# A change to a kernel

A Trainium2 kernel in raw Bass. Each change is traced through the code before it is run; then its result is given, and at the end why.

## The inputs

From the reference program:

~~~python
D_MODEL = 1024
BATCH = 1
SEQ = 128
DEPTH = 2
DEC_BATCH = 1
DEC_SEQ = 512
PAST_LEN = 128
GRID_W = 64
POOL_WINDOWS = (2, 4, 8, 16)
POOL_GROUP = 128
POOL_WIDTH = POOL_GROUP * len(POOL_WINDOWS)
N_HEADS = 8
QK_NOPE = 64
QK_ROPE = 32
QK_HEAD = QK_NOPE + QK_ROPE
V_HEAD = 64
Q_RANK = 384
KV_RANK = 256
ATTN_WIDTH = N_HEADS * V_HEAD
MIX_WIDTH = POOL_WIDTH + ATTN_WIDTH
IN_WIDTH = POOL_WIDTH + Q_RANK + KV_RANK + QK_ROPE
N_EXPERTS = 16
N_GROUPS = 4
EXPERTS_PER_GROUP = N_EXPERTS // N_GROUPS
TOP_K = 2
D_EXPERT = 256
ROPE_BASE = 10000.0
EPS = 1e-6
Q_BLOCK = 128
kernel_name = 'hybrid_pool_mla_moe_diffusion_step'
_drawn_inputs = setup_inputs
def setup_inputs(seed: int = 0) -> dict:
    key = jax.random.key(seed)
    ks = jax.random.split(key, 32)
    def nrm(k, shape, s):
        return jax.random.normal(k, shape, jnp.float32) * s
    def gain(k, shape):
        return 1.0 + 0.05 * jax.random.normal(k, shape, jnp.float32)
    return {
        'x_prompt': nrm(ks[0], (BATCH, SEQ, D_MODEL), 1.0),
        'x_sample': nrm(ks[1], (DEC_BATCH, DEC_SEQ, D_MODEL), 1.0),
        'cache_ckv': nrm(ks[2], (DEC_BATCH, DEPTH, PAST_LEN, KV_RANK), 1.0),
        'cache_krope': nrm(ks[3], (DEC_BATCH, DEPTH, PAST_LEN, QK_ROPE), 1.0),
        'c': nrm(ks[4], (DEC_BATCH, D_MODEL), 1.0),
        'c_ctx': nrm(ks[5], (D_MODEL,), 1.0),
        'ada_w': nrm(ks[6], (DEPTH, D_MODEL, 6 * D_MODEL), 0.5 * D_MODEL ** -0.5),
        'ada_b': nrm(ks[7], (DEPTH, 6 * D_MODEL), 0.02),
        'norm1_g': gain(ks[8], (DEPTH, D_MODEL)),
        'norm2_g': gain(ks[9], (DEPTH, D_MODEL)),
        'w_in': nrm(ks[10], (DEPTH, D_MODEL, IN_WIDTH), D_MODEL ** -0.5),
        'pool_w': nrm(ks[11], (DEPTH, len(POOL_WINDOWS), POOL_GROUP, POOL_GROUP), POOL_GROUP ** -0.5),
        'pool_scale': gain(ks[12], (DEPTH, POOL_WIDTH)),
        'q_a_norm_g': gain(ks[13], (DEPTH, Q_RANK)),
        'w_uq': nrm(ks[14], (DEPTH, Q_RANK, N_HEADS * QK_HEAD), Q_RANK ** -0.5),
        'kv_a_norm_g': gain(ks[15], (DEPTH, KV_RANK)),
        'w_ukv': nrm(ks[16], (DEPTH, KV_RANK, N_HEADS * (QK_NOPE + V_HEAD)), KV_RANK ** -0.5),
        'q_norm_g': gain(ks[17], (DEPTH, QK_HEAD)),
        'k_norm_g': gain(ks[18], (DEPTH, QK_HEAD)),
        'w_out': nrm(ks[19], (DEPTH, MIX_WIDTH, D_MODEL), MIX_WIDTH ** -0.5),
        'router_w': nrm(ks[20], (D_MODEL, N_EXPERTS), D_MODEL ** -0.5),
        'router_b': nrm(ks[21], (N_EXPERTS,), 0.01),
        'w_gate': nrm(ks[22], (DEPTH, N_EXPERTS, D_MODEL, D_EXPERT), D_MODEL ** -0.5),
        'w_up': nrm(ks[23], (DEPTH, N_EXPERTS, D_MODEL, D_EXPERT), D_MODEL ** -0.5),
        'w_down': nrm(ks[24], (DEPTH, N_EXPERTS, D_EXPERT, D_MODEL), D_EXPERT ** -0.5),
    }
def setup_inputs(seed=0):
    import zlib
    import numpy as np
    out = dict(_drawn_inputs(seed))
    spreads = {}
    factors = {'cache_ckv': 2.916,
     'cache_krope': 5.507,
     'q_a_norm_g': 6.488,
     'q_norm_g': 8.0,
     'k_norm_g': 8.0}
    for name, (base, spread) in spreads.items():
        noise = np.random.default_rng([zlib.crc32(name.encode()), seed]).standard_normal(out[name].shape)
        drawn = base * np.exp(spread * noise) if base else spread * noise
        out[name] = jnp.asarray(drawn.astype(out[name].dtype))
    for name, factor in factors.items():
        out[name] = (out[name] * factor).astype(out[name].dtype)
    return out
~~~

## The kernel

This version passes the check below. Parts that the changes do not touch are left out, as marked.

~~~python
from contextlib import ExitStack
import numpy as np
import concourse.bass as bass
from concourse import mybir
F32 = mybir.dt.float32
I32 = mybir.dt.int32
U32 = mybir.dt.uint32
ALU = mybir.AluOpType
ACT = mybir.ActivationFunctionType
AX = mybir.AxisListType
P = 128
DEPTH = 2
D = 1024
DC = D // P
SEQ, DEC = 128, 512
NT = (SEQ + DEC) // P
NTOK = NT * P
GRID_W = 64
WINDOWS = (2, 4, 8, 16)
NG = len(WINDOWS)
POOLW = NG * P
H = 8
NOPE, ROPE, VH = 64, 32, 64
# ... lines 24 to 31 left out
NKT = NT + 1
NLK = NKT - 1
CTX = NKT - 1
NPIECE = 6
HALF = 512
# ... lines 37 to 44 stand in the diff
STEPS = NT + NG
TURNS = [("h", 0)]
for s_ in range(STEPS):
    TURNS += [("h", s_ + 1)] if s_ + 1 < NT else []
    TURNS += [("low", s_)] if s_ <= NT else []
    TURNS += [("q", s_ - 3)] if 0 <= s_ - 3 < NT else []
    TURNS += [("k", s_ - 2)] if 0 <= s_ - 2 <= NT else []
TURN_AT = {name: i for i, name in enumerate(TURNS)}
NTURN = len(TURNS)
GROUPS = [(0, 0), (0, 1), (0, 2), (1, 0), (1, 1), (1, 2)]
LAYER_GROUPS = [[1, 2, 3], [4, 5]]
ADA_UNIT = 8
def constants():
    cols, at = [], {}
# ... lines 59 to 61 left out
        at[name] = (sum(c.shape[1] for c in cols), a.shape[1])
        cols.append(full)
    put("ident", np.eye(P, dtype=np.float32))
# ... lines 65 to 77 left out
    edge = np.ones((NG, 16), np.float32)
    for g, w in enumerate(WINDOWS):
# ... lines 80 to 89 left out
    put("block", np.tile(np.arange(NBLK, dtype=np.float32)[None], (P, 1)))
# ... lines 91 to 94 left out
def step_kernel(nc, x_prompt, x_sample, cache_ckv, cache_krope, c, c_ctx, ada_w, ada_b, norm1_g, norm2_g, w_in, pool_w,
                pool_scale, q_a_norm_g, w_uq, kv_a_norm_g, w_ukv, q_norm_g, k_norm_g, w_out, router_w, router_b,
                w_gate, w_up, w_down, consts, y_prompt, y_sample, new_ckv, new_krope, const_at):
    es = ExitStack()
    with es:
        def sb(name, shape, dt=F32):
            return es.enter_context(nc.sbuf_tensor(name, shape, dt))
        def sem(name):
            return es.enter_context(nc.semaphore(name))
        x = sb("x", [P, NT, D])
        actT = sb("actT", [P, DC, NTOK])
        big = sb("big", [P, 39552])
        cst = sb("cst", [P, sum(n for _, n in const_at.values())])
        part_s = sb("part_s", [P, HALF])
        bias_s = sb("bias_s", [P, HALF])
        condT = sb("condT", [P, DC, 32])
        gcol = sb("gcol", [P, DC, 2])
        scol = sb("scol", [P, DC, 2])
        gn1 = sb("gn1", [P, DC])
        ctl = sb("ctl", [P, 2], I32)
        pairs = sb("pairs", [P, 1])
        rw = sb("rw", [P, DC, NE])
        rb = sb("rb", [P, NE])
        gq = sb("gq", [P, QH])
        gk = sb("gk", [P, QH])
        pscale = sb("pscale", [P, NG])
        kr = sb("kr", [P, NKT, ROPE])
        krr = sb("krr", [P, NKT, ROPE])
        rope_t = sb("rope_t", [P, 2, ROPE])
        ss = sb("ss", [P, 2 * NT])
        rs = sb("rs", [P, 2 * NT])
        head_ss = sb("head_ss", [P, 2, 2, H])
        head_rs = sb("head_rs", [P, 2, 2, H])
        kr_ss = sb("kr_ss", [P, NKT])
        low_ss = sb("low_ss", [P, NT, 2])
        low_rs = sb("low_rs", [P, NT, 2])
# ... lines 131 to 137 stand in the diff
        gates2 = sb("gates2", [P, 2 * NT])
        idx = sb("idx", [P, NBLK], U32)
        eid = sb("eid", [P, NBLK], I32)
        def k_(name):
            a, n = const_at[name]
            return cst[:, a:a + n]
        ident = k_("ident")
# ... lines 145 to 152 left out
        def at(lo, *shape):
            return view(big, lo, shape)
# ... lines 155 to 157 left out
        wuq = at(9472, QC, H * QH)
        wukv = at(11776, KC, H * (NOPE + VH))
        pw = at(13824, NG, P)
        u = at(0, NG, PW)
        pa, pb = at(NG * PW, PW), at((NG + 1) * PW, PW)
        qT = at(14336, H, NTOK)
        kT = at(19456, H, NKT * P)
        V = at(25600, NKT, H * VH)
# ... lines 166 to 168 left out
        qn = at(31232, H, QH)
        kn = at(32000, H, QH)
# ... lines 171 to 173 left out
        cache_n, ckv_keep = at(36480, KVR), at(36736, KVR)
        rq = [at(36992 + 128 * i, H, 16) for i in range(4)]
        sq_q, sq_k, sq_kr = at(37504, H, QH), at(38272, H, NOPE), at(38784, ROPE)
        sq_cq, sq_ckv = at(38816, QR), at(39200, KVR)
# ... lines 178 to 186 stand in the diff
        rt = 26624
        sel_s = view(big, rt, (NT * EG, GE))
        sig = view(big, rt + 80, (NT * EG, GE))
        cmp4 = view(big, rt + 160, (NT * EG, GE, GE))
        eq4 = view(big, rt + 480, (NT * EG, GE, GE))
        chosen = view(big, rt + 800, (NT * EG, GE))
        rank = view(big, rt + 880, (NT * EG, GE))
        gsc = view(big, rt + 960, (NT, EG))
        gcmp = view(big, rt + 980, (NT, EG, EG))
        geq = view(big, rt + 1060, (NT, EG, EG))
        best = view(big, rt + 1140, (NT, EG))
        mask = view(big, rt + 1160, (NT, NE))
        gts = view(big, rt + 1240, (NT, NE))
        den = view(big, rt + 1320, (NT,))
        hot = view(big, rt + 1330, (2, NT, NE))
        slot1 = view(big, rt + 1490, (NT, NE))
        pick = view(big, rt + 1570, (2, NT))
        nbc = view(big, rt + 1590, (NE, 5))
        nb = view(big, rt + 1670, (NE,))
        endb = view(big, rt + 1690, (NE,))
        start = view(big, rt + 1710, (NE,))
        ecmp = view(big, rt + 1730, (NBLK, NE))
        eidf = view(big, rt + 2146, (NBLK,))
        slot_p = view(big, rt + 2180, (2 * NT,))
        slot_q = view(big, rt + 2190, (2 * NT,))
        onep = view(big, rt + 2736, (2 * NT, P))
        oneb = view(big, rt + 2736 + 2 * NT * P, (2 * NT, NBLK))
        prod = view(big, rt + 2520, (2, NT, NE))
        pcmp = view(big, rt + 2680, (NBLK // 2,))
# ... lines 216 to 224 left out
        bank = [es.enter_context(nc.psum_tensor(f"bank{i}", [P, HALF], F32)) for i in range(4, 8)]
        pair = [es.enter_context(nc.psum_tensor(f"pair{i}", [P, 2 * HALF], F32)) for i in range(2)]
        tb4, tb5, o6, a7 = bank
        kv_bank = [o6, a7]
        def in_bank(s):
            return pair[1] if s == 1 else pair[0]
        h2_rows = nc.dram_tensor("h2_rows", [NTOK, D], F32, kind="Internal").ap()
        y_rows = nc.dram_tensor("y_rows", [NSLOT, D], F32, kind="Internal").ap()
        mod_rows = nc.dram_tensor("mod_rows", [len(GROUPS), 2, 2 * D], F32, kind="Internal").ap()
        ld_cond, ld_x, ld_route = sem("ld_cond"), sem("ld_x"), sem("ld_route")
# ... lines 235 to 238 left out
        ld_wo = [sem("ld_wo0"), sem("ld_wo1")]
# ... lines 240 to 246 left out
        y_fill = sem("y_fill")
# ... lines 248 to 252 left out
        def lsem(name, count):
            per_layer[name] = (sem(name), count)
            return per_layer[name][0]
        dv, pl = sem("dve_chain"), sem("pool_chain")
        x_sq, x_rs, h_ready = (lsem(n, 2 * NT) for n in ("x_sq", "x_rs", "h_ready"))
        t_mm, t_a, t_d = (lsem(n, NTURN) for n in ("t_mm", "t_a", "t_d"))
        h2_t, h2_ta, h2_td = (lsem(n, NT) for n in ("h2_t", "h2_ta", "h2_td"))
        h_st = [lsem("h_st0", 48), lsem("h_st1", 32)]
        in_mm, in_act, in_dve = (lsem(n, NT + NG) for n in ("in_mm", "in_act", "in_dve"))
        low_sq, low_r = (lsem(n, NT) for n in ("low_sq", "low_r"))
        q_mm, q_sq, q_ss, q_rs, q_n, q_rd = (lsem(n, NT) for n in ("q_mm", "q_sq", "q_ss", "q_rs", "q_n", "q_rd"))
        kv_mm, k_sq, k_ss, k_rs, v_cp, k_n, k_rd, krr_s = (lsem(n, NT + 1) for n in (
# ... lines 265 to 273 stand in the diff
        c_hi, c_x = lsem("c_hi", NT), lsem("c_x", NT)
        by_layer = [[sem(f"{n}{l}") for n in ("b_t", "b_ta", "b_td", "b_sil", "b_act", "b_at", "b_atc", "b_ya", "b_yd",
                                              "b_st0_", "b_st1_")] for l in range(DEPTH)]
        def passed(s, l):
            return next((n for t, n in per_layer.values() if t is s), 0) * l
        ctx_of = lambda t: 0 if t == 0 else 1
        key_tile = lambda t: CTX if t == 0 else t
        KV_ORDER = [0] + [key_tile(t) for t in range(NT)]
        G_ORDER = list(reversed(range(NG)))
        block = es.enter_context(nc.Block())
        @block.sync
        def _(sp):
            L = lambda s: passed(s, l)
            l = 0
            def load_bias(gi):
# ... lines 289 to 292 left out
                for c2 in range(2):
                    sp.dma_start(bias_s[c2:P:32, :], ada_b[layer, 2048 * g:2048 * (g + 1)].rearrange("(j n) -> j n", n=HALF))\
                      .then_inc(ld_bias, 16)
            def ada_rows(gi, k):
                layer, g = GROUPS[gi]
                return ada_w[layer, k * P:(k + 1) * P, 2048 * g:2048 * (g + 1)].rearrange("p (j n) -> p j n", n=HALF)
            def load_layer(l):
                sp.dma_start(win_q[:, :, :], w_in[l, :, POOLW:INW].rearrange("(k p) n -> p k n", p=P)).then_inc(ld_win, 16)
                sp.dma_start(cache_n, cache_ckv[0, l]).then_inc(ld_small, 16)
                for dst, src in ((gqa, q_a_norm_g), (gkva, kv_a_norm_g), (gq[:, :], q_norm_g), (gk[:, :], k_norm_g)):
                    sp.dma_start(dst, src[l].rearrange("(a n) -> a n", a=1).broadcast_to([P, dst.shape[1]]))\
# ... lines 304 to 311 left out
            sp.dma_start(crow[0:8], c_ctx.rearrange("(k p) -> k p", p=P)).then_inc(ld_cond, 16)
            sp.dma_start(crow[8:16], c.rearrange("b (k p) -> (b k) p", p=P)).then_inc(ld_cond, 16)
            sp.dma_start(cst[:, :], consts).then_inc(ld_cond, 16)
# ... lines 315 to 318 left out
                    sp.dma_start(x[:, 1:NT, :], x_sample[0].rearrange("(t p) d -> p t d", p=P)).then_inc(ld_x, 16)
                    sp.dma_start(gn1[:, :], norm1_g[0].rearrange("(k p) -> p k", p=P), allow_slow_non_contiguous=True)\
                      .then_inc(ld_gn1, 16)
                sp.dma_start(first_w[k], ada_rows(0, k)).then_inc(ld_first[k // 2], 16)
# ... lines 323 to 328 stand in the diff
                    sp.dma_start(ada_ring[k % 2], ada_rows(gi, k)).then_inc(ld_ada[k % 2], 16)
                def rows_out(gi):
                    layer, g = GROUPS[gi]
                    if g == 0:
                        return
                    sp.wait_ge(ada_ev, gi + 1)
                    for c2 in range(2):
                        sp.dma_start(mod_rows[gi, c2].rearrange("(j n) -> j n", n=HALF), part_s[c2:P:32, :])\
# ... lines 337 to 341 left out
                def spread(dst, gi, lo, count):
                    for c2 in range(2):
                        row = mod_rows[gi, c2, lo:lo + D].rearrange("(a n) -> a n", a=1)
                        sp.dma_start(dst[:, c2, :], row.broadcast_to([P, D])).then_inc(count, 16)
                sp.wait_ge(t_mm, L(t_mm) + NTURN)
                for n, gi in enumerate(LAYER_GROUPS[l]):
                    load_ada(gi, 0)
                    load_ada(gi, 1)
                    if n > 0:
                        rows_out(gi - 1)
# ... lines 352 to 370 stand in the diff
                spread(G, 3 * l + 2, 0, ld_sg)
                sp.dma_start(gain, norm2_g[l].rearrange("(a n) -> a n", a=1).broadcast_to([P, D])).then_inc(ld_sg, 16)
                sp.wait_ge(op_g, L(op_g) + 2 * NT)
                spread(gate, 3 * l + 2, D, ld_gate)
                sp.wait_ge(eid_ready, l + 1)
                n_pairs = sp.value_load(ctl[0:1, 0:1], min_val=NBLK_MIN // 2, max_val=NBLK // 2)
                before = sp.value_load(ctl[0:1, 1:2], min_val=0, max_val=DEPTH * NBLK // 2)
# ... lines 378 to 396 left out
            for t in range(NT):
                sp.wait_ge(c_x, done + t + 1)
                dst = y_prompt[0] if t == 0 else y_sample[0, (t - 1) * P:t * P, :]
                sp.dma_start(dst, x[:, t, :]).then_inc(out_done, 16)
            sp.wait_ge(out_done, (DEPTH + NT) * 16)
        @block.tensor
        def _(pe):
            mm, tr = nc.tensor.matmul, nc.tensor.transpose
            L = lambda s: passed(s, l)
            l = 0
            pe.sem_inc(gu_used, 2)
            pe.sem_inc(dn_used, 2)
            pe.wait_ge(ld_cond, 16 * 3)
            tr(a7[:, 0:16], crow, ident[0:16, 0:16]).then_inc(cond_t, 1)
            pe.wait_ge(cond_s, 1)
            def ada_step(gi, k):
# ... lines 413 to 424 left out
                for j in range(4):
                    m = mm(a7[32 * j:32 * j + 32, :], condT[:, k, :], w[:, j, :], start=(k == 0), stop=(k == DC - 1),
                           tile_position=(0, 32 * j), skip_group_check=True)
                m.then_inc(ada_used, 1)
                if k == DC - 1:
                    pe.wait_ge(ada_used, gi * DC + DC)
                    pe.sem_inc(ada_mm, 1)
# ... lines 432 to 439 left out
            for l in range(DEPTH):
# ... lines 441 to 470 left out
                def in_part(t, part):
# ... lines 472 to 484 left out
                    if part == 1:
                        m.then_inc(in_mm, 1)
                def pool_in(n, part):
# ... lines 488 to 497 left out
                    if part == 1:
                        m.then_inc(in_mm, 1)
                def q_proj(t):
# ... lines 501 to 508 left out
                    for n in range(2):
                        for k in range(QC):
                            m = mm(pair[1][:, n * HALF:n * HALF + 4 * QH], cqT[t % 2][:, k, :],
                                   wuq[:, k, n * 4 * QH:(n + 1) * 4 * QH], start=(k == 0), stop=(k == QC - 1))
                    m.then_inc(q_mm, 1)
                def kv_proj(j):
# ... lines 515 to 523 left out
                    for n in range(2):
                        for k in range(KC):
                            m = mm(kv_bank[n][:, :], ckvT[j % 2][:, k, :], wukv[:, k, n * HALF:(n + 1) * HALF],
# ... lines 527 to 550 left out
                def pool_out(g):
                    if g == 0:
                        pe.wait_ge(pool_d, L(pool_d) + NG)
                        pe.wait_ge(s_exp, L(s_exp) + NU)
                    if g >= 2:
                        pe.wait_ge(pool_ea, L(pool_ea) + g - 1)
                        pe.wait_ge(pool_ed, L(pool_ed) + g - 1)
                    mm(pair[g % 2][:, 0:DEC], pw[:, g, :], u[:, g, LAT0:LAT0 + DEC], start=True, stop=True)
# ... lines 559 to 565 stand in the diff
                            pe.wait_ge(t_d, L(t_d) + NTURN)
                            pe.wait_ge(in_act, L(in_act) + NT + NG)
                            pe.wait_ge(in_dve, L(in_dve) + NT + NG)
                        else:
                            pe.wait_ge(q_sq, L(q_sq) + NT)
                            pe.wait_ge(q_rd, L(q_rd) + NT)
                    else:
                        pe.wait_ge(s_exp, L(s_exp) + un - 1)
                    q = qT[0:QH, h, t * P:(t + 1) * P]
                    dst = pair[un % 2]
                    if t == 0:
                        m = mm(dst[:, 0:P], q, kT[0:QH, h, CTX * P:NKT * P], start=True, stop=True)
                    else:
                        mm(dst[:, 0:HALF], q, kT[0:QH, h, 0:HALF], start=True, stop=True)
# ... lines 580 to 629 stand in the diff
                    if n == DC * 3 + 1 and len(groups) == 3:
# ... lines 631 to 637 stand in the diff
                    pe.wait_ge(h_ready, L(h_ready) + NT + t + 1)
                    if t > 0:
                        pe.wait_ge(h2_ta, L(h2_ta) + t)
                        pe.wait_ge(h2_td, L(h2_td) + t)
                    for k in range(DC):
                        m = tr((tb4, tb5)[k // 4][:, (k % 4) * P:(k % 4 + 1) * P], xn[t % 2][:, k * P:(k + 1) * P], ident)
                    m.then_inc(h2_t, 1)
                def route(t):
# ... lines 646 to 649 left out
                    for k in range(DC):
                        m = mm(o6[:, t * NE:(t + 1) * NE], actT[:, k, t * P:(t + 1) * P], rw[:, k, :],
                               start=(k == 0), stop=(k == DC - 1))
                    return m
                for n in range(2):
                    pe.wait_ge(ld_wo[n], (l + 1) * 16)
                    for t in range(NT):
# ... lines 657 to 659 left out
                        dst = pair[(j % 4) // 2][:, (j % 2) * HALF:(j % 2 + 1) * HALF]
                        for k in range(DC):
                            m = mm(dst, actT[:, k, t * P:(t + 1) * P], wo[n][:, k, :], start=(k == 0),
# ... lines 663 to 673 left out
                pos = pair[0][:, 0:(NT + 1) * NE].rearrange("p (t e) -> p t e", e=NE)
                mm(pos[:, 0:NT, :], k_("before"), mask, start=True, stop=False, skip_group_check=True)
                for i in range(NT):
                    after = NT - i
                    m = mm(pos[:, i + 1:i + 1 + after, :], k_("ones"),
                           mask[:, i, :].unsqueeze(1).broadcast_to([P, after, NE]), start=False, stop=(i == NT - 1),
                           skip_group_check=True)
                m.then_inc(r_tot, 1)
                pe.wait_ge(r_one, L(r_one) + 1)
                for j in range(2 * NT):
                    m = mm(pair[1][:, 0:NBLK], onep[:, j, :], oneb[:, j, :], start=(j == 0), stop=(j == 2 * NT - 1))
                m.then_inc(r_pe1, 1)
                b_t, b_ta, b_td, b_sil, b_act, b_at, b_atc, b_ya, b_yd, *b_st = by_layer[l]
                pe.sem_inc(b_at, 2)
                pe.wait_ge(r_ctl, L(r_ctl) + 1)
                n_pairs = pe.value_load(ctl[0:1, 0:1], min_val=NBLK_MIN // 2, max_val=NBLK // 2)
                before = pe.value_load(ctl[0:1, 1:2], min_val=0, max_val=DEPTH * NBLK // 2)
                with pe.Fori(0, n_pairs) as i:
                    for s in range(2):
# ... lines 693 to 699 left out
                        for k in range(DC):
                            dst = pair[0][:, k * P:(k + 1) * P] if s == 0 else (o6, a7)[k // 4][:, k % 4 * P:(k % 4 + 1) * P]
# ... lines 702 to 713 left out
                    def down(s):
                        pe.wait_ge(b_atc, i * 2 + (s + 2))
                        pe.wait_ge(ld_dn[s], (before + i) * 16 + 16)
                        for n in range(2):
                            dst = pair[1][:, n * HALF:(n + 1) * HALF] if s == 0 else (tb4, tb5)[n][:, :]
# ... lines 719 to 740 left out
        def _(act):
# ... lines 742 to 754 left out
            def scale_first(l, t):
                act.wait_ge(c_in[t], (l + 1) * 32)
                f(comb[2 * t], comb[2 * t], ACT.Copy, scale=gates2[:, t:t + 1]).then_inc(c_hi, 1)
            for l in range(DEPTH):
# ... lines 759 to 767 left out
                def evac_low(j):
                    if j == 0:
                        act.sem_inc(t_a, 1)
# ... lines 771 to 774 left out
                    f(cqT[(j - 1) % 2], tb4[:, 0:QR].rearrange("p (k n) -> p k n", n=P), ACT.Copy).then_inc(t_a, 1)
                def evac_heads(dst, tile, kind, n):
                    act.wait_ge(t_mm, L(t_mm) + TURN_AT[kind, n] + 1)
                    f(dst[0:QH, 0:4, tile * P:(tile + 1) * P], tb4[0:QH, :].rearrange("p (k n) -> p k n", n=P),
                      ACT.Copy).then_inc(t_a, 1)
                def low_squares(t):
                    act.wait_ge(in_mm, L(in_mm) + t + 1)
# ... lines 782 to 785 left out
                    f(sq_ckv, src[:, HALF:HALF + KVR], ACT.Square, accum_out=low_ss[:, t, 1:2]).then_inc(low_sq, 1)
                    f(kr[:, key_tile(t), :], src[:, HALF + KVR:HALF + KVR + ROPE], ACT.Copy).then_inc(in_act, 1)
                def u_evac(n):
                    act.wait_ge(in_mm, L(in_mm) + NT + n + 1)
                    if n == 0:
                        act.wait_ge(pool_z, L(pool_z) + 1)
                    f(u[:, G_ORDER[n], LAT0:LAT0 + DEC], pair[0][:, 0:DEC], ACT.Copy).then_inc(in_act, 1)
                def q_squares(t):
# ... lines 794 to 796 left out
                    for n in range(2):
                        m = f(sq_q[:, 4 * n:4 * n + 4, :],
                              pair[1][:, n * HALF:n * HALF + 4 * QH].rearrange("p (h d) -> p h d", d=QH), ACT.Square)
                    m.then_inc(q_sq, 1)
                def kv_read(j):
                    kt = KV_ORDER[j]
# ... lines 803 to 805 left out
                    f(sq_kr, kr[:, kt, :], ACT.Square, accum_out=kr_ss[:, kt:kt + 1])
# ... lines 807 to 810 left out
                    for n in range(2):
                        m = f(V[:, kt, n * 256:(n + 1) * 256].rearrange("p (h d) -> p h d", d=VH),
                              kv_bank[n][:, :].rearrange("p (h d) -> p h d", d=P)[:, :, NOPE:P], ACT.Copy)
# ... lines 814 to 829 left out
                for s in range(STEPS):
# ... lines 831 to 840 left out
                    if s == 0:
                        act.wait_ge(in_act, L(in_act) + 1)
                        act.dma_start(new_krope[0, l], kr[:, CTX, :]).then_inc(out_done, 16)
                    if s == 1:
                        act.wait_ge(keep_s, L(keep_s) + 1)
                        act.dma_start(new_ckv[0, l], ckv_keep).then_inc(keep_out, 16)
# ... lines 847 to 854 left out
                    if 0 <= s - 2 <= NT:
                        evac_heads(kT, KV_ORDER[s - 2], "k", s - 2)
                def pool_evac(g):
                    act.wait_ge(pool_mm, L(pool_mm) + g + 1)
# ... lines 859 to 889 stand in the diff
                    act.wait_ge(h2_t, L(h2_t) + t + 1)
                    f(actT[:, 0:4, t * P:(t + 1) * P], tb4[:, :].rearrange("p (k n) -> p k n", n=P), ACT.Copy)\
                        .then_inc(h2_ta, 1)
                for t in range(NT + 1):
# ... lines 894 to 900 left out
                f(sig, o6[:, 0:NT * NE].rearrange("p (a b) -> p a b", b=GE), ACT.Exp, scale=-1.0).then_inc(r_e, 1)
                act.wait_ge(r_ctl, L(r_ctl) + 1)
                act.wait_ge(y_fill, 16 * (NBLK - NBLK_MIN))
                n_pairs = act.value_load(ctl[0:1, 0:1], min_val=NBLK_MIN // 2, max_val=NBLK // 2)
                before = act.value_load(ctl[0:1, 1:2], min_val=0, max_val=DEPTH * NBLK // 2)
                b_t, b_ta, b_td, b_sil, b_act, b_at, b_atc, b_ya, b_yd, *b_st = by_layer[l]
                for count, n in ((b_ta, 1), (b_atc, 1), (b_ya, 1), (b_st[0], 16), (b_st[1], 16)):
                    act.sem_inc(count, n)
                with act.Fori(0, n_pairs) as i:
                    for s in range(2):
                        b = i * 2 + s
                        act.wait_ge(b_t, b + 1)
                        src = pair[0][:, 0:HALF] if s == 0 else o6[:, :]
                        f(xgT[s][:, 0:4, :], src.rearrange("p (k n) -> p k n", n=P), ACT.Copy).then_inc(b_ta, 1)
                    for s in range(2):
                        act.wait_ge(gu_used, (before + i) * 2 + (s + 3))
                        f(sil[s], (tb4, tb5)[s][:, 0:DE], ACT.Silu).then_inc(b_sil, 1)
                        act.wait_ge(b_at, i * 2 + (s + 3))
                        f(acT[s][:, :, :], (o6, a7)[s][:, 0:2 * P].rearrange("p (k n) -> p k n", n=P), ACT.Copy)\
                            .then_inc(b_atc, 1)
                    for s in range(2):
# ... lines 922 to 924 left out
                        f(yb[s][:, 0:HALF], (pair[1][:, 0:HALF], tb4[:, :])[s], ACT.Copy).then_inc(b_ya, 1)
                        act.wait_ge(b_ya, b + 2)
                        act.wait_ge(b_yd, b + 2)
                        act.dma_start(y_rows[bass.ds(b * P, P), :], yb[s]).then_inc(b_st[s], 16)
                act.wait_ge(b_st[0], n_pairs * 16 + 16)
                act.wait_ge(b_st[1], n_pairs * 16 + 16)
                act.sem_inc(y_done, 1)
# ... lines 932 to 934 left out
        def _(pool):
# ... lines 936 to 939 left out
            for l in range(DEPTH):
                def link(ins):
                    ins.then_inc(pl, 1)
                    chain[0] += 1
                    pool.wait_ge(pl, chain[0])
# ... lines 945 to 953 left out
                def rope_key(j):
                    kt = KV_ORDER[j]
# ... lines 956 to 959 left out
                    if not 1 <= kt <= NT - 1:
                        tt(krr[:, kt, :], kr[:, kt, :], gk[:, NOPE:QH], ALU.mult).then_inc(krr_s, 1)
# ... lines 962 to 971 left out
                    tt(krr[:, kt, hr:ROPE], krr[:, kt, hr:ROPE], c2[:, hr:ROPE], ALU.add).then_inc(krr_s, 1)
                def head_rs_of(j, which):
                    s_ = head_ss[:, j % 2, which, :]
                    if which == 1:
                        kt = KV_ORDER[j]
# ... lines 977 to 997 left out
                pool.wait_ge(ld_cond, 16 * 3)
                for t in range(NT if l == 0 else 3):
                    row_rs(t)
                for s in range(STEPS + 1):
# ... lines 1002 to 1006 left out
                    if s == NT:
                        pool.wait_ge(in_mm, L(in_mm) + NT)
# ... lines 1009 to 1066 left out
        def _(ve):
# ... lines 1068 to 1074 left out
            def link(ins):
                ins.then_inc(dv, 1)
                chain[0] += 1
                ve.wait_ge(dv, chain[0])
# ... lines 1079 to 1098 left out
            def columns_out(gi):
                layer, _ = GROUPS[gi]
# ... lines 1101 to 1109 left out
            def bc(a, n):
                return a.unsqueeze(2).broadcast_to([P, a.shape[1], n])
            for l in range(DEPTH):
# ... lines 1113 to 1139 left out
                def low_norm(t):
# ... lines 1141 to 1148 left out
                    if t == 0:
                        if l > 0:
                            ve.wait_ge(keep_out, 16 * l)
# ... lines 1152 to 1156 left out
                def u_evac(n):
                    ve.wait_ge(in_mm, L(in_mm) + NT + n + 1)
                    if n == 0:
                        ve.wait_ge(pool_z, L(pool_z) + 1)
                    v.tensor_copy(u[:, G_ORDER[n], CTX0:CTX0 + SEQ], pair[0][:, HALF:HALF + SEQ]).then_inc(in_dve, 1)
                def evac_low(j):
# ... lines 1163 to 1165 left out
                    v.tensor_copy(ckvT[j % 2], tb5[:, 0:KVR].rearrange("p (k n) -> p k n", n=P)).then_inc(t_d, 1)
# ... lines 1167 to 1198 left out
                def k_norm(j):
                    kt = KV_ORDER[j]
# ... lines 1201 to 1205 left out
                    for n in range(2):
                        m = v.tensor_tensor(
                            kn[:, 4 * n:4 * n + 4, 0:NOPE],
                            kv_bank[n][:, :].rearrange("p (h d) -> p h d", d=P)[:, :, 0:NOPE],
                            bc(r[:, 4 * n:4 * n + 4], NOPE), ALU.mult)
                    m.then_inc(k_rd, 1)
                    ve.wait_ge(krr_s, L(krr_s) + j + 1)
                    v.tensor_tensor(kn[:, :, NOPE:QH], krr[:, kt, :].unsqueeze(1).broadcast_to([P, H, ROPE]),
                                    bc(r, ROPE), ALU.mult)
                    ve.wait_ge(k_rd, L(k_rd) + j + 1)
                    v.tensor_tensor(kn[:, :, 0:NOPE], kn[:, :, 0:NOPE],
                                    gk[:, 0:NOPE].unsqueeze(1).broadcast_to([P, H, NOPE]), ALU.mult).then_inc(k_n, 1)
                def evac_heads(dst, tile, kind, n):
                    ve.wait_ge(t_mm, L(t_mm) + TURN_AT[kind, n] + 1)
                    v.tensor_copy(dst[0:QH, 4:8, tile * P:(tile + 1) * P],
                                  tb5[0:QH, :].rearrange("p (k n) -> p k n", n=P)).then_inc(t_d, 1)
# ... lines 1222 to 1235 left out
                for s in range(STEPS):
# ... lines 1237 to 1258 left out
                    if 0 <= s - 2 <= NT:
                        evac_heads(kT, KV_ORDER[s - 2], "k", s - 2)
                    if 0 <= s - 2 < NT:
                        q_rest(s - 2)
# ... lines 1263 to 1269 stand in the diff
                    if un >= 2:
# ... lines 1271 to 1300 stand in the diff
                    if n == DC * 3 + 2 and len(groups) == 3:
                        columns_out(3)
                for g in range(NG):
                    ve.wait_ge(pool_mm, L(pool_mm) + g + 1)
                    v.tensor_scalar(actT[:, g, 0:P], pair[g % 2][:, HALF:HALF + SEQ], pscale[:, g:g + 1], None, ALU.mult)\
# ... lines 1306 to 1311 left out
                for j in range(2 * NT):
                    n, t = divmod(j, NT)
# ... lines 1314 to 1316 left out
                    src = pair[(j % 4) // 2][:, (j % 2) * HALF:(j % 2 + 1) * HALF]
                    v.tensor_tensor(out_s[j % 4], src, gate[:, ctx_of(t), n * HALF:(n + 1) * HALF], ALU.mult)\
# ... lines 1319 to 1327 left out
                link(v.reciprocal(sig, sig))
                rb_b = rb[:, :].unsqueeze(1).broadcast_to([P, NT, NE])
                by_tile = lambda a: a.rearrange("p (t g) k -> p t (g k)", t=NT)
                link(tt(by_tile(sel_s), by_tile(sig), rb_b, ALU.add))
                def ranks(out, val, gt, eq, n):
                    q = val.shape[1]
                    a = val.unsqueeze(3).broadcast_to([P, q, n, n])
                    b = val.unsqueeze(2).broadcast_to([P, q, n, n])
                    tt(gt, b, a, ALU.is_gt)
                    link(tt(eq, b, a, ALU.is_equal))
                    low_b = k_("lower").unsqueeze(1).broadcast_to([P, q, n * n])
# ... lines 1339 to 1347 left out
                tt(mask.rearrange("p t (g k) -> p (t g) k", k=GE), chosen,
                   best.rearrange("p t g -> p (t g)").unsqueeze(2).broadcast_to([P, NT * EG, GE]), ALU.mult)\
# ... lines 1350 to 1353 left out
                link(v.reciprocal(den, den))
                link(tt(gts, gts, bc(den, NE), ALU.mult))
                ve.wait_ge(r_tot, L(r_tot) + 1)
                tot = pair[0][:, NT * NE:(NT + 1) * NE]
                link(tt(nbc, bc(tot, 5), k_("kblock").unsqueeze(1).broadcast_to([P, NE, 5]), ALU.is_gt))
# ... lines 1359 to 1361 left out
                link(tt(ecmp, endb.unsqueeze(1).broadcast_to([P, NBLK, NE]), bc(k_("block"), NE), ALU.is_le))
# ... lines 1363 to 1369 left out
                ve.sem_inc(eid_ready, 1)
                ve.sem_inc(r_ctl, 1)
# ... lines 1372 to 1399 left out
                v.tensor_copy(idx[:, :], pair[1][:, 0:NBLK]).then_inc(r_idx, 1)
                b_t, b_ta, b_td, b_sil, b_act, b_at, b_atc, b_ya, b_yd, *b_st = by_layer[l]
                for count, n in ((b_td, 1), (b_act, 2), (b_yd, 1)):
                    ve.sem_inc(count, n)
                n_pairs = ve.value_load(ctl[0:1, 0:1], min_val=NBLK_MIN // 2, max_val=NBLK // 2)
                before = ve.value_load(ctl[0:1, 1:2], min_val=0, max_val=DEPTH * NBLK // 2)
                with ve.Fori(0, n_pairs) as i:
# ... lines 1407 to 1410 left out
                    for s in range(2):
                        ve.wait_ge(b_sil, i * 2 + s + 1)
                        ve.wait_ge(b_at, i * 2 + s + 1)
                        v.tensor_tensor(act_n[s], sil[s], (tb4, tb5)[s][:, DE:2 * DE], ALU.mult).then_inc(b_act, 1)
                    for s in range(2):
# ... lines 1416 to 1418 left out
                        v.tensor_copy(yb[s][:, HALF:D], (pair[1][:, HALF:2 * HALF], tb5[:, :])[s]).then_inc(b_yd, 1)
# ... lines 1420 to 1425 left out
    table, at = constants()
# ... lines 1427 to 1439 left out
~~~

## The check

Each version is built for the chip and then run in the instruction-level simulator with its race detector on. The run must end, and the outputs must be finite and agree with the reference within bounds. A version can fail by a data race, a semaphore race, a deadlock, NaN or inf, wrong values, a read of memory that it has not written, or a refusal by the build. The simulator fills memory that was never written with NaN and refuses most reads of bytes that still belong to an earlier tile.

## Change 1, to the kernel above

~~~diff
--- before.py
+++ after.py
@@ -37,8 +37,13 @@
 NBLK = 26
 NBLK_MIN = 2 * NTOK // P
 NSLOT = NBLK * P
-UNITS = [(t, h) for t in range(NT) for h in range(H)]
+NGRP = H
+UNITS = [(0, h, -1) for h in range(H)]
+for g_ in range(NGRP):
+    UNITS += [(1 + 2 * (g_ % 2) + i, 2 * (g_ // 2) + hh, g_) for i in range(2) for hh in range(2)]
 NU = len(UNITS)
+LAST_OF = {UNITS[n][2]: n for n in range(NU)}
+PV_AT = {LAST_OF[g_] + 3: g_ for g_ in range(-1, NGRP)}
 GAP = 16
 PW = GAP + SEQ + GAP + DEC + GAP
 CTX0, LAT0 = GAP, GAP + SEQ + GAP
@@ -131,7 +136,7 @@
         nmax = sb("nmax", [P, 2])
         mx = sb("mx", [P, 2])
         esum = sb("esum", [P, NU])
-        rsum = sb("rsum", [P, H])
+        rsum = sb("rsum", [P, 2])
         slot_i = sb("slot_i", [P, 2 * NT], U32)
         slot_a = sb("slot_a", [P, 2 * NT], U32)
         slot_b = sb("slot_b", [P, 2 * NT], U32)
@@ -178,9 +183,11 @@
         first_w = [at(14336 + 2048 * k, 4, HALF) for k in range(DC)]
         wo = [at(4128 + 4096 * n, DC, HALF) for n in range(2)]
         ada_ring = [at(28672 + 2048 * i, 4, HALF) for i in range(2)]
-        prob = [at(32768 + 640 * i, NLK, P) for i in range(2)]
-        probT = [at(34048 + 640 * i, NLK, P) for i in range(2)]
-        onat = at(35328, HALF)
+        prob = [at(32768 + 640 * i, NLK, P) for i in range(3)]
+        flat = actT[:, :, :].rearrange("p a b -> p (a b)")
+        probT = [flat[:, 0:2 * NLK * 2 * P].rearrange("p (a k n) -> p a k n", a=2, n=2 * P),
+                 big[:, 34688:34688 + 2 * NLK * 2 * P].rearrange("p (a k n) -> p a k n", a=2, n=2 * P)]
+        probT_c = at(12320, H, P)
         gate = at(37504, 2, D)
         S, G, gain = at(14336, 2, D), at(16384, 2, D), at(18432, D)
         out_s = [at(19456 + HALF * i, HALF) for i in range(4)]
@@ -265,9 +272,9 @@
             "kv_mm", "k_sq", "k_ss", "k_rs", "v_cp", "k_n", "k_rd", "krr_s"))
         keep_s, keep_out, pool_z = lsem("keep_s", 1), lsem("keep_out", 16), lsem("pool_z", 1)
         pool_d, pool_mm, pool_ea, pool_ed = (lsem(n, NG) for n in ("pool_d", "pool_mm", "pool_ea", "pool_ed"))
-        s_sc, s_mx, s_exp, s_pt, s_pta, s_ptb, s_pv = (lsem(n, NU) for n in (
-            "s_sc", "s_mx", "s_exp", "s_pt", "s_pta", "s_ptb", "s_pv"))
-        s_on, s_ot, s_otc = (lsem(n, NT) for n in ("s_on", "s_ot", "s_otc"))
+        s_sc, s_mx, s_exp, s_nm, s_pt, s_pta, s_ptb = (lsem(n, NU) for n in (
+            "s_sc", "s_mx", "s_exp", "s_nm", "s_pt", "s_pta", "s_ptb"))
+        s_pv, s_oc = lsem("s_pv", 1 + NGRP), lsem("s_oc", 1 + NGRP // 2)
         op_mm, op_g, op_x = (lsem(n, 2 * NT) for n in ("op_mm", "op_g", "op_x"))
         r_mm, r_e, r_mask, r_tot, r_one, r_pe1, r_idx, r_ctl, y_done = (lsem(n, 1) for n in (
             "r_mm", "r_e", "r_mask", "r_tot", "r_one", "r_pe1", "r_idx", "r_ctl", "y_done"))
@@ -323,6 +330,10 @@
             load_layer(0)
             sp.dma_start(rw[:, :, :], router_w.rearrange("(k p) e -> p k e", p=P)).then_inc(ld_route, 16)
             sp.dma_start(rb[:, :], router_b.rearrange("(a e) -> a e", a=1).broadcast_to([P, NE])).then_inc(ld_route, 16)
+            rest = y_rows[NBLK_MIN * P:, :].rearrange("(t p) (a n) -> p t a n", p=P, n=P)
+            sp.wait_ge(ld_cond, 16 * 3)
+            for t in range(NBLK - NBLK_MIN):
+                sp.dma_start(rest[:, t], ident.unsqueeze(1).broadcast_to([P, DC, P])).then_inc(y_fill, 16)
             for l in range(DEPTH):
                 def load_ada(gi, k):
                     sp.wait_ge(ada_used, gi * DC + k - 1)
@@ -352,19 +363,14 @@
                     load_bias(gi)
                     for k in range(2, DC):
                         load_ada(gi, k)
-                    if n == 0:
-                        sp.wait_ge(in_mm, L(in_mm) + NT + NG)
-                        for h in range(2):
-                            sp.dma_start(wo[h][:, :, :], w_out[l, :, h * HALF:(h + 1) * HALF]
-                                         .rearrange("(k p) n -> p k n", p=P)).then_inc(ld_wo[h], 16)
+                for h in range(2):
+                    sp.dma_start(wo[h][:, :, :], w_out[l, :, h * HALF:(h + 1) * HALF]
+                                 .rearrange("(k p) n -> p k n", p=P)).then_inc(ld_wo[h], 16)
                 rows_out(LAYER_GROUPS[l][-1])
                 if l == 0:
                     sp.wait_ge(ada_cs, 1)
                     sp.dma_start(gn1[:, :], norm1_g[1].rearrange("(k p) -> p k", p=P), allow_slow_non_contiguous=True)\
                       .then_inc(ld_gn1, 16)
-                    rest = y_rows[NBLK_MIN * P:, :].rearrange("(t p) (a n) -> p t a n", p=P, n=P)
-                    for t in range(NBLK - NBLK_MIN):
-                        sp.dma_start(rest[:, t], ident.unsqueeze(1).broadcast_to([P, DC, P])).then_inc(y_fill, 16)
                 sp.wait_ge(s_sc, L(s_sc) + NU)
                 sp.wait_ge(mod_st, 64 * (l + 1))
                 spread(S, 3 * l + 1, D, ld_sg)
@@ -559,7 +565,7 @@
                     mm(pair[g % 2][:, HALF:HALF + SEQ], pw[:, g, :], u[:, g, CTX0:CTX0 + SEQ], start=True, stop=True)\
                         .then_inc(pool_mm, 1)
                 def scores(un):
-                    t, h = UNITS[un]
+                    t, h, _ = UNITS[un]
                     if un < 2:
                         if un == 0:
                             pe.wait_ge(t_a, L(t_a) + NTURN)
@@ -580,50 +586,47 @@
                         m = mm(dst[:, HALF:NLK * P], q, kT[0:QH, h, HALF:NLK * P], start=True, stop=True)
                     m.then_inc(s_sc, 1)
                 def turn_prob(un):
-                    t, h = UNITS[un]
-                    pe.wait_ge(s_exp, L(s_exp) + un + 1)
+                    t, h, g = UNITS[un]
+                    pe.wait_ge(s_nm, L(s_nm) + un + 1)
                     if un > 0:
                         pe.wait_ge(s_pta, L(s_pta) + un)
                         pe.wait_ge(s_ptb, L(s_ptb) + un)
                     for k in range(1 if t == 0 else NLK):
                         dst = tb4[:, k * P:(k + 1) * P] if k < 3 else tb5[:, (k - 3) * P:(k - 2) * P]
-                        m = tr(dst, prob[un % 2][:, k, :], ident)
+                        m = tr(dst, prob[un % 3][:, k, :], ident)
                     m.then_inc(s_pt, 1)
-                def weigh(un):
-                    t, h = UNITS[un]
-                    pe.wait_ge(s_pta, L(s_pta) + un + 1)
-                    pe.wait_ge(s_ptb, L(s_ptb) + un + 1)
-                    if un == 0:
+                def weigh(g):
+                    pe.wait_ge(s_pta, L(s_pta) + LAST_OF[g] + 1)
+                    pe.wait_ge(s_ptb, L(s_ptb) + LAST_OF[g] + 1)
+                    if g < 0:
                         pe.wait_ge(k_sq, L(k_sq) + NT + 1)
                         pe.wait_ge(v_cp, L(v_cp) + NT + 1)
                         pe.wait_ge(k_rd, L(k_rd) + NT + 1)
-                    if h == 0 and t > 0:
-                        pe.wait_ge(s_on, L(s_on) + t)
-                    tiles = [CTX] if t == 0 else list(range(NLK))
-                    for k, kt in enumerate(tiles):
-                        m = mm(o6[:, h * VH:(h + 1) * VH], probT[un % 2][:, k, :], V[:, kt, h * VH:(h + 1) * VH],
-                               start=(k == 0), stop=(k == len(tiles) - 1))
+                        for h in range(H):
+                            m = mm(o6[VH * (h % 2):VH * (h % 2) + VH, (h // 2) * P:(h // 2 + 1) * P],
+                                   V[:, CTX, h * VH:(h + 1) * VH], probT_c[:, h, :], start=True, stop=True,
+                                   tile_position=(0, VH * (h % 2)), skip_group_check=True)
+                        m.then_inc(s_pv, 1)
+                        return
+                    hp, half = divmod(g, 2)
+                    if half == 0:
+                        pe.wait_ge(s_oc, L(s_oc) + 1 + hp)
+                    for kt in range(NLK):
+                        for hh in range(2):
+                            h = 2 * hp + hh
+                            m = mm(o6[VH * hh:VH * hh + VH, half * 2 * P:(half + 1) * 2 * P], V[:, kt, h * VH:(h + 1) * VH],
+                                   probT[g % 2][:, hh, kt, :], start=(kt == 0), stop=(kt == NLK - 1),
+                                   tile_position=(0, VH * hh), skip_group_check=True)
                     m.then_inc(s_pv, 1)
-                def turn_out(t):
-                    pe.wait_ge(s_on, L(s_on) + t + 1)
-                    pe.wait_ge(s_pta, L(s_pta) + min(NU, (t + 1) * H + 1))
-                    for k in range(4):
-                        m = tr(tb4[:, k * P:(k + 1) * P], onat[:, k * P:(k + 1) * P], ident)
-                    m.then_inc(s_ot, 1)
-                    pe.wait_ge(s_otc, L(s_otc) + t + 1)
-                scores(0)
-                for un in range(NU + 2):
-                    if un + 1 < NU:
-                        scores(un + 1)
-                    if 1 <= un <= NU:
-                        weigh(un - 1)
-                    if un == NU:
-                        pool_out(0)
-                        pool_out(1)
-                    if un >= H + 1 and (un - 1) % H == 0:
-                        turn_out((un - 1) // H - 1)
+                for un in range(NU + 4):
                     if un < NU:
-                        turn_prob(un)
+                        scores(un)
+                    if un in PV_AT:
+                        weigh(PV_AT[un])
+                    if 0 <= un - 2 < NU:
+                        turn_prob(un - 2)
+                    if NU <= un < NU + 2:
+                        pool_out(un - NU)
                     n = un - ADA_UNIT
                     if 0 <= n < DC * len(groups):
                         ada_step(groups[n // DC], n % DC)
@@ -631,7 +634,7 @@
                         ada_columns(3)
                 pool_out(2)
                 pool_out(3)
-                pe.wait_ge(s_otc, L(s_otc) + NT)
+                pe.wait_ge(s_oc, L(s_oc) + 1 + NGRP // 2)
                 pe.wait_ge(pool_ea, L(pool_ea) + NG)
                 pe.wait_ge(pool_ed, L(pool_ed) + NG)
                 def turn_h2(t):
@@ -859,31 +862,44 @@
                     f(actT[:, g, P:NTOK], pair[g % 2][:, 0:DEC], ACT.Copy, scale=pscale[:, g:g + 1])\
                         .then_inc(pool_ea, 1)
                 def exps(un):
-                    t, _ = UNITS[un]
+                    t, _, _ = UNITS[un]
                     n = 1 if t == 0 else NLK
                     act.wait_ge(s_mx, L(s_mx) + un + 1)
-                    if un >= 2:
-                        act.wait_ge(s_pt, L(s_pt) + un - 1)
-                    f(prob[un % 2][:, 0:n, :], pair[un % 2][:, 0:n * P].rearrange("p (k n) -> p k n", n=P), ACT.Exp,
+                    if un >= 3:
+                        act.wait_ge(s_pt, L(s_pt) + un - 2)
+                    f(prob[un % 3][:, 0:n, :], pair[un % 2][:, 0:n * P].rearrange("p (k n) -> p k n", n=P), ACT.Exp,
                       bias=nmax[:, un % 2:un % 2 + 1], scale=SCALE, accum_out=esum[:, un:un + 1]).then_inc(s_exp, 1)
-                for un in range(NU + 2):
+                def prob_evac(un):
+                    t, h, g = UNITS[un]
+                    act.wait_ge(s_pt, L(s_pt) + un + 1)
+                    if t == 0:
+                        f(probT_c[:, h, :], tb4[:, 0:P], ACT.Copy).then_inc(s_pta, 1)
+                        return
+                    if un == LAST_OF[0] + 1:
+                        act.wait_ge(keep_out, L(keep_out) + 16)
+                    if g >= 2:
+                        act.wait_ge(s_pv, L(s_pv) + g)
+                    c0 = ((t - 1) % 2) * P
+                    f(probT[g % 2][:, h % 2, 0:3, c0:c0 + P], tb4[:, 0:3 * P].rearrange("p (k n) -> p k n", n=P), ACT.Copy)\
+                        .then_inc(s_pta, 1)
+                def heads_out(g):
+                    if g >= 0 and g % 2 == 0:
+                        return
+                    act.wait_ge(s_pv, L(s_pv) + g + 2)
+                    if g < 0:
+                        m = f(actT[:, 4:8, 0:P], o6[:, :].rearrange("p (k n) -> p k n", n=P), ACT.Copy)
+                    else:
+                        m = f(actT[:, 4 + g // 2, P:NTOK], o6[:, :], ACT.Copy)
+                    m.then_inc(s_oc, 1)
+                for un in range(NU + 4):
                     if un < NU:
                         exps(un)
-                    if un == NU:
-                        pool_evac(0)
-                        pool_evac(1)
-                    if un >= H + 1 and (un - 1) % H == 0:
-                        t = (un - 1) // H - 1
-                        act.wait_ge(s_ot, L(s_ot) + t + 1)
-                        f(actT[:, 4:8, t * P:(t + 1) * P], tb4[:, :].rearrange("p (k n) -> p k n", n=P), ACT.Copy)\
-                            .then_inc(s_otc, 1)
-                    if un < NU:
-                        n = 1 if UNITS[un][0] == 0 else 3
-                        act.wait_ge(s_pt, L(s_pt) + un + 1)
-                        if un >= 2:
-                            act.wait_ge(s_pv, L(s_pv) + un - 1)
-                        f(probT[un % 2][:, 0:n, :], tb4[:, 0:n * P].rearrange("p (k n) -> p k n", n=P), ACT.Copy)\
-                            .then_inc(s_pta, 1)
+                    if un in PV_AT:
+                        heads_out(PV_AT[un])
+                    if 0 <= un - 2 < NU:
+                        prob_evac(un - 2)
+                    if NU <= un < NU + 2:
+                        pool_evac(un - NU)
                 pool_evac(2)
                 pool_evac(3)
                 def evac_h2(t):
@@ -1263,7 +1279,7 @@
                     if 0 <= s - 1 <= NT:
                         k_norm(s - 1)
                 def maxes(un):
-                    t, _ = UNITS[un]
+                    t, _, _ = UNITS[un]
                     n = P if t == 0 else NLK * P
                     ve.wait_ge(s_sc, L(s_sc) + un + 1)
                     link(v.tensor_reduce(mx[:, un % 2:un % 2 + 1], pair[un % 2][:, 0:n], AX.X, ALU.max))
@@ -1271,30 +1287,34 @@
                         ve.wait_ge(s_exp, L(s_exp) + un - 1)
                     v.tensor_scalar(nmax[:, un % 2:un % 2 + 1], mx[:, un % 2:un % 2 + 1], -SCALE, None, ALU.mult)\
                         .then_inc(s_mx, 1)
-                def tile_out(t):
-                    ve.wait_ge(s_exp, L(s_exp) + (t + 1) * H)
-                    link(v.reciprocal(rsum[:, :], esum[:, t * H:(t + 1) * H]))
-                    ve.wait_ge(s_pv, L(s_pv) + (t + 1) * H)
-                    if t > 0:
-                        ve.wait_ge(s_ot, L(s_ot) + t)
-                    v.tensor_tensor(onat.rearrange("p (h d) -> p h d", d=VH),
-                                    o6[:, :].rearrange("p (h d) -> p h d", d=VH), bc(rsum[:, :], VH), ALU.mult)\
-                        .then_inc(s_on, 1)
-                maxes(0)
-                for un in range(NU + 1):
-                    if un + 1 < NU:
-                        maxes(un + 1)
-                    if un >= H and un % H == 0:
-                        tile_out(un // H - 1)
+                def normalise(un):
+                    n = 1 if UNITS[un][0] == 0 else NLK
+                    ve.wait_ge(s_exp, L(s_exp) + un + 1)
+                    if un >= 2:
+                        ve.wait_ge(s_nm, L(s_nm) + un - 1)
+                    link(v.reciprocal(rsum[:, un % 2:un % 2 + 1], esum[:, un:un + 1]))
+                    p = prob[un % 3][:, 0:n, :]
+                    v.tensor_scalar(p, p, rsum[:, un % 2:un % 2 + 1], None, ALU.mult).then_inc(s_nm, 1)
+                def prob_evac(un):
+                    t, h, g = UNITS[un]
+                    if t == 0:
+                        ve.sem_inc(s_ptb, 1)
+                        return
+                    ve.wait_ge(s_pt, L(s_pt) + un + 1)
+                    if un == LAST_OF[0] + 1:
+                        ve.wait_ge(keep_out, L(keep_out) + 16)
+                    if g >= 2:
+                        ve.wait_ge(s_pv, L(s_pv) + g)
+                    c0 = ((t - 1) % 2) * P
+                    v.tensor_copy(probT[g % 2][:, h % 2, 3:NLK, c0:c0 + P],
+                                  tb5[:, 0:2 * P].rearrange("p (k n) -> p k n", n=P)).then_inc(s_ptb, 1)
+                for un in range(NU + 2):
                     if un < NU:
-                        ve.wait_ge(s_pt, L(s_pt) + un + 1)
-                        if UNITS[un][0] == 0:
-                            ve.sem_inc(s_ptb, 1)
-                        else:
-                            if un >= 2:
-                                ve.wait_ge(s_pv, L(s_pv) + un - 1)
-                            v.tensor_copy(probT[un % 2][:, 3:NLK, :], tb5[:, 0:2 * P].rearrange("p (k n) -> p k n", n=P))\
-                                .then_inc(s_ptb, 1)
+                        maxes(un)
+                    if 0 <= un - 1 < NU:
+                        normalise(un - 1)
+                    if 0 <= un - 2 < NU:
+                        prob_evac(un - 2)
                     n = un - ADA_UNIT
                     if n >= DC and n % DC == 0 and n // DC <= len(groups):
                         ada_evac(groups[n // DC - 1])
~~~

### Trace

1. Hunks in order.
- Constants: `UNITS` becomes 8 context units (g = -1) plus 8 groups of 4. `LAST_OF` and `PV_AT` are added.
- `rsum` shrinks to [P, 2].
- `big` layout: `prob` gets 3 slots. `probT[0]` lies in `actT`, `probT[1]` in `big` 34688 on, `probT_c` at 12320. `onat` goes.
- Semaphores: `s_nm` and `s_oc` are added, `s_on`, `s_ot` and `s_otc` go, and `s_pv` counts 9.
- Sync: the `y_fill` DMAs move before the layers. The `wo` loads move after the ada loads and lose their `in_mm` wait.
- PE: `scores`, `turn_prob`, the transposed `weigh` into `o6`, a new loop, and an `s_oc` wait before h2.
- ACT: `exps`, `prob_evac`, `heads_out`. DVE: `normalise`, `prob_evac`, a new loop.

2. Indices. NT=5, H=8, NKT=6, NLK=5, CTX=5. NU = 8 + 32 = 40, as before. Group g covers tiles 1,2 (even) or 3,4 (odd) and heads 2(g//2), +1, so all 32 pairs occur once. `LAST_OF[-1]`=7 and `LAST_OF[g]`=11+4g. `PV_AT` keys are 10, 14, ..., 42, inside range(44). `s_pv` gets 9 = 1+NGRP. `s_oc` gets increments for g=-1,1,3,5,7, five = 1+NGRP//2. Layer offsets agree.

3. Does the product land correctly? `V[:, kt, h*VH:...]` is stationary, [128 keys, 64], and `probT` moves 256 columns, giving 64 head dims by 2 tiles of queries. Columns `half*256` + `c0` equal (t-1)*128 for t=1..4. Rows 64*hh hold head 2hp+hh, so `actT[:, 4+g//2, P:NTOK]` receives features in head order. Context: pair h//2 goes to its 128-column block, then to `actT[:, 4:8, 0:P]`. Division by the sum now happens in `normalise`, per query partition before the transpose, which is the same mathematics.

4. Written bits in `o6`. For g>=0 two accumulation groups are open together, at partitions 0-63 and 64-127. The Trainium skill (PSUM page) states that the first-matmul flag clears bits over the bank times the written quadrants, so these are independent. The `half`=1 start clears bits of finished `half`=0 columns but leaves their data. Context matmuls are each single. Every output is within 2 KiB, and start partitions 0 and 64 match `tile_position`.

5. PE-ACT-DVE cycle, middle trip un=18. PE: `scores(18)` needs s_exp 17, from `exps(16)` on ACT trip 16. `weigh(1)` needs s_pta and s_ptb 16, from `prob_evac(15)` on trip 17. `turn_prob(16)` needs s_nm 17, given by DVE trip 17. ACT: `exps(18)` needs s_pt 16, PE trip 17; `heads_out(1)` needs s_pv 3, which `weigh(1)` gives; `prob_evac(16)` has g=2 and needs s_pv 2, from `weigh(0)` on trip 14. DVE: `maxes(18)`, `normalise(17)`, `prob_evac(16)` each need something PE or ACT issues earlier in the same or a prior trip. No cycle.

6. First trips: trip 0 does scores, maxes, exps; trip 1 adds `normalise(0)`; trip 2 `turn_prob(0)`. Last: trip 41 evacuates unit 39, trip 42 runs `weigh(7)` and `heads_out(7)`. `pool_out(0)` on trip 40 waits s_exp NU, satisfied by `exps(39)`. `pool_out(2)` after the loop needs evacuations ACT and DVE reach without further PE work.

7. Slot reuse. `prob[un % 3]` is rewritten after s_pt >= un-2, meaning unit un-3 is transposed. `rsum[un % 2]` waits s_nm >= un-1, and the reciprocal is linked before its scalar read. `probT[g % 2]` waits s_pv >= g, reached by `weigh(g-2)`. `tb4`/`tb5`: `turn_prob` waits both counts. `o6`: `weigh(2)` waits s_oc 2, after `heads_out(1)`; `half`=1 writes while no reader is active, since only odd groups are read out.

8. `sem_inc(s_ptb, 1)` for context units lost its s_pt wait. Can it meet the wrong wait? Context units never write `tb5`. Unit 8, the first that does, waits s_ptb 8, and earlier `tb5` readers are closed by `pe.wait_ge(t_d, L(t_d) + NTURN)`. The increments all come from DVE in program order.

9. Is `actT` 0..2560 free for `probT[0]`? That is exactly chunks 0-3 (4*640). Its readers `in_part` and `pool_in` precede the scores on PE, and matmuls complete in order. At the end `pool_evac(0)` writes chunk 0 after pool_mm, issued after `weigh(6)` on trip 38; `weigh(7)` reads `probT[1]`.

10. `probT[1]` spans 34688..37248; `prob` ends at exactly 34688. It covers `cache_n`, `ckv_keep`, `rq[0]` and `rq[1]`. The outgoing `ckv_keep` DMA is closed by `wait_ge(keep_out, L(keep_out) + 16)` at unit 12 on both writers. The rope scratch and norm inputs feed projections and turns that PE finished before any s_pt. Layer 1's `load_layer` call is in left-out lines. `gate` starts at 37504. Who owned 35840..36480 is in left-out lines.

11. `probT_c` is 12320..13344: above `wo[1]` (ends 12320), below `pw` (13824), over `wukv`, whose `kv_proj` readers precede `turn_prob(0)` on PE.

12. `wo` lost the in_mm wait. `load_ada(gi, 7)` for the last group waits ada_used 30 in layer 0 and 46 in layer 1, incremented inside the unit loop, behind every `pool_in` on PE. That orders the overwritten projection weights.

13. `a7` was released by `weigh(0)`'s k_sq, v_cp and k_rd waits on trip 1; now `weigh`'s come at trip 10, while `ada_step` starts at trip 8 behind k_sq, v_cp and k_rd waits of its own. Is `a7` still being read? The k turn needs `k_n`, issued after DVE waits k_rd. ACT's V copies precede its last `evac_heads`, covered by t_a NTURN in `scores(0)`, and ACT is a strict FIFO; its later exps feed s_exp too. `weigh(-1)` keeps the explicit waits for `o6`.

14. Removed `s_otc` guarded `tb4` before h2. `s_oc` 5 follows `prob_evac(39)` on ACT, and `weigh(7)` waits s_ptb 40 for `tb5`.

15. `y_fill`: source `ident` is preceded by the ld_cond 48 wait; 16 DMAs give 256, which ACT awaits in full before its stores. Semaphore count falls by one.

16. ada pacing: DVE trip 16 reaches `ada_evac` after `prob_evac(14)`, and PE issued `turn_prob(14)` before its trip-16 ada step. No stall.

17. Weighing: no fault is found. The riskiest access is `probT[1]` over the old low-rank scratch, closed by the keep_out waits and the PE chain; the early `a7` write is second, closed by `pe.wait_ge(t_a, L(t_a) + NTURN)` and k_n. Residual doubt lies in left-out occupants and waits. The forecast is a pass.

Verdict before the run: it passes the check (chance of passing: 83 in 100).

### Result

The version passed the check. It also gave the right result on a Trainium2 chip.

## Why change 1 passed

A near version failed with a data race:

~~~text
RaceCondition: Single-core race (core 0)
READ(cst) without proper synchronization with prior op WRITE(cst) that updates ld_cond to 48, but this READ only waited on ld_cond >= 0. Both are SDMA packets (numbered per (queue, engine) ring, over the whole run, in the order their producers registered them): prior is packets on HWDGE queue of SP (qSPDynamicHW) engines 0,1,2,3,4,5,6,7,8,9,10,11,12,13,14,15 (#2 on engine 0); current is packets on HWDGE queue of SP (qSPDynamicHW) engines 0,1,2,3,4,5,6,7,8,9,10,11,12,13,14,15 (#30 on engine 0): same ring (engine 0), but no packet from #2 up to (not including) #30 carries DMB, and a bit on the l [cut]
[cut]
~~~

From that version to this one:

~~~diff
--- before.py
+++ after.py
@@ -332,4 +332,5 @@
             sp.dma_start(rb[:, :], router_b.rearrange("(a e) -> a e", a=1).broadcast_to([P, NE])).then_inc(ld_route, 16)
             rest = y_rows[NBLK_MIN * P:, :].rearrange("(t p) (a n) -> p t a n", p=P, n=P)
+            sp.wait_ge(ld_cond, 16 * 3)
             for t in range(NBLK - NBLK_MIN):
                 sp.dma_start(rest[:, t], ident.unsqueeze(1).broadcast_to([P, DC, P])).then_inc(y_fill, 16)
@@ -875,4 +876,6 @@
                         f(probT_c[:, h, :], tb4[:, 0:P], ACT.Copy).then_inc(s_pta, 1)
                         return
+                    if un == LAST_OF[0] + 1:
+                        act.wait_ge(keep_out, L(keep_out) + 16)
                     if g >= 2:
                         act.wait_ge(s_pv, L(s_pv) + g)
@@ -1299,4 +1302,6 @@
                         return
                     ve.wait_ge(s_pt, L(s_pt) + un + 1)
+                    if un == LAST_OF[0] + 1:
+                        ve.wait_ge(keep_out, L(keep_out) + 16)
                     if g >= 2:
                         ve.wait_ge(s_pv, L(s_pv) + g)
~~~

The easiest break is the moved `y_fill` source read. `rest` is filled from `ident`, a slice of `cst`, and `cst` is the third DMA counted by `ld_cond`. Here `sp.wait_ge(ld_cond, 16 * 3)` stands before the sixteen copies.

The near version lacks that line. Its message names the pair: WRITE(cst) updating `ld_cond` to 48, and a READ that waited only on `ld_cond >= 0`, both on SP's ring. The rule comes from the Trainium skill's DMA page: descriptors on one engine and queue start in order, but a later one may read before an earlier one has finished writing. A wait for the full completion count orders them. In the kernel before the change, the copies stood after waits on `t_mm` and `ada_cs`. Work by PE, itself behind `ld_cond` at 48, led to `t_mm`.

The second exposed place is `probT[1]`, columns 34688 to 37248 of `big`. It covers `ckv_keep` (36736 to 36992), which an outgoing DMA reads. Unit 12 is the first writer of `probT[1]`, and both ACT and DVE wait there for `act.wait_ge(keep_out, L(keep_out) + 16)` or its `ve` twin. The near version lacks these too, but its cut message does not show that pair, so that hazard is code reasoning, not run separately.

The trace in hindsight. The forecast was right. Step 15 decided it: 26 - 10 = 16 copies, 256 counts, behind `ld_cond` at 48. Step 10 closed the `keep_out` hazard. Recounting the schedule (last `PV_AT` key 42, nine `s_pv`, five `s_oc`), layouts and ada counts 30 and 46 agrees. Step 10 left the owner of columns 35840 to 36480 and layer 1's `load_layer` call open. Step 13's order of the last V copy before the last `evac_heads` rests partly on left-out lines. The pass settles those doubts for the checker, and the chip run gave the right result.

To carry over. When DMAs are moved earlier in a kernel, list the waits they used to stand behind and check that the source's own load is still awaited to its full count, even on the same queue. When a buffer is laid over old scratch, check for an outgoing DMA that still reads it.
